# A change to a kernel

A Trainium2 kernel in raw Bass. Each change is traced through the code before it is run; then its result is given, and at the end why.

## The inputs

From the reference program:

~~~python
D_MODEL = 1024
BATCH = 1
SEQ = 256
DEPTH = 1
CHUNK = 64
GLA_HEADS = 4
GLA_DK = 64
GLA_DV = 128
GLA_GATE_RANK = 16
GLA_TAU = 16.0
ATT_HEADS = 8
ATT_DH = 64
IDX_HEADS = 8
IDX_DH = 32
TOPK_MAX = 256
Q_BLOCK = CHUNK
REL_BUCKETS = 32
REL_MAX_DIST = 128
N_GROUPS = 4
EXPERTS_PER_GROUP = 8
N_EXPERTS = N_GROUPS * EXPERTS_PER_GROUP
EXPERT_TOPK = 2
D_EXPERT = 128
EPS = 1e-6
GLA_QK_W = GLA_HEADS * GLA_DK
GLA_V_W = GLA_HEADS * GLA_DV
ATT_W = ATT_HEADS * ATT_DH
IDX_Q_W = IDX_HEADS * IDX_DH
SPLITS = (GLA_QK_W, GLA_QK_W, GLA_V_W, GLA_V_W, GLA_GATE_RANK, ATT_W, ATT_W, ATT_W, IDX_Q_W, IDX_DH, IDX_HEADS, D_MODEL, D_MODEL)
D_IN = 2 * GLA_QK_W + 2 * GLA_V_W + GLA_GATE_RANK + 3 * ATT_W + IDX_Q_W + IDX_DH + IDX_HEADS + 2 * D_MODEL
HEAD_DIM = 64
N_HEADS_FOX = 8
N_HEADS_DIL = 8
D_FOX = N_HEADS_FOX * HEAD_DIM
D_DIL = N_HEADS_DIL * HEAD_DIM
D_MIX = D_FOX + D_DIL
D_PROJ = 3 * D_FOX + 3 * D_DIL + N_HEADS_FOX
BLOCK = 128
ROPE_THETA = 10000.0
NEG = -1e30
def setup_inputs(seed=0):
    out = dict(first_inputs(seed))
    for name, value in second_inputs(seed + 1).items():
        if name != "x":
            out[name + "_2"] = value
    return out
def setup_inputs(seed=0):
    import zlib
    import numpy as np
    out = dict(_drawn_inputs(seed))
    spreads = {}
    factors = {'g_gla': 3.052,
     'g_q': 8.0,
     'g_k': 4.145,
     'b_re': 8.0,
     'q_norm_fox_2': 4.034,
     'q_norm_dil_2': 3.678,
     'k_norm_dil_2': 3.412,
     'out_norm_fox_2': 10.774,
     'out_norm_dil_2': 11.099,
     'b_router_group_2': 15.439,
     'b_router_expert_2': 27.009,
     'norm_ffn_2': 5.396}
    for name, (base, spread) in spreads.items():
        noise = np.random.default_rng([zlib.crc32(name.encode()), seed]).standard_normal(out[name].shape)
        drawn = base * np.exp(spread * noise) if base else spread * noise
        out[name] = jnp.asarray(drawn.astype(out[name].dtype))
    for name, factor in factors.items():
        out[name] = (out[name] * factor).astype(out[name].dtype)
    return out
~~~

## The kernel

This version passes the check below. Parts that the changes do not touch are left out, as marked.

~~~python
from contextlib import ExitStack
import numpy as np
import concourse.bass as bass
from concourse import mybir
F32 = mybir.dt.float32
I32 = mybir.dt.int32
ALU = mybir.AluOpType
ACT = mybir.ActivationFunctionType
AX = mybir.AxisListType
P = 128
T, D = 256, 1024
TT = T // P
# ... lines 13 to 20 left out
NE, NG, EPG = 32, 4, 8
NR_COLS = NG + NE
F1, F2 = 128, 512
EPS = 1e-6
NEG = -1e30
PICKED = -3e38
NEVER = 3e38
SLOTS = 32
NOWHERE = 4 * T
EG = 4
NGRP = NE // EG
RING = 6
SLOT = 4096
QA, KA, VA, RA, AL, QB, KB, VB, QI, KI, WI, GA, GB = (
    0, 256, 512, 1024, 1536, 1552, 2064, 2576, 3088, 3344, 3376, 3384, 4408)
R_MIX, R_FFN, R_MIX2, R_FFN2, R_OFOX, R_ODIL, R_GLA, R_GQ, R_GK, R_FQ, R_FK = (
    0, 8, 16, 24, 32, 36, 40, 41, 42, 43, 44)
NROWS = 45
C_ID, C_AFTER, C_BEFORE, C_ONES, C_UPTO, C_IOTA, C_CHUNK, C_COS, C_SIN, C_TOK, C_FOLD, C_ADM = (
# ... lines 40 to 45 left out
def shape_constants():
    c = np.zeros((P, NCONST1), np.float32)
    i, j = np.arange(P)[:, None], np.arange(P)[None, :]
    c[:, C_ID:C_ID + P] = i == j
    c[:, C_AFTER:C_AFTER + P] = (i > j) & (i // CHUNK == j // CHUNK)
# ... lines 51 to 57 stand in the diff
    inv = (1.0 / np.power(np.float32(10000.0), np.arange(0, DH, 2, dtype=np.float32) / np.float32(DH))).astype(np.float32)
    t, s = np.arange(T)[:, None], np.arange(T)[None, :]
    ang = np.arange(T, dtype=np.float32)[:, None] * inv[None, :]
    def tiles(a):
        return a.reshape(TT, P, -1).transpose(1, 0, 2).reshape(P, -1)
    c[:, C_COS:C_COS + TT * 32] = tiles(np.cos(ang))
    c[:, C_SIN:C_SIN + TT * 32] = tiles(np.sin(ang))
    c[:, C_ADM:C_ADM + TT * T] = tiles(np.where(s < (t // CHUNK + 1) * CHUNK, 0.0, NEG))
    c2 = np.zeros((P, NCONST2), np.float32)
# ... lines 67 to 82 left out
def program(nc, a, out):
    with ExitStack() as ctx:
# ... lines 85 to 90 left out
        x_sb = xx[:, 0:TT * D].rearrange("p (t d) -> p t d", t=TT)
        xnT = xx[:, TT * D:SLOT].rearrange("p (k t) -> p k t", k=KD)
# ... lines 93 to 96 left out
        b_route = sb("b_route", [P, 2, NR_COLS])
# ... lines 98 to 101 left out
        posm = sb("posm", [P, TT, NE + 2 * EG])
# ... lines 103 to 167 left out
        junk = kb3(12, TT, D)
        lg = kb(20, TT * NR_COLS).rearrange("p (t n) -> p t n", t=TT)
        sel = kb(21, TT * NE).rearrange("p (t n) -> p t n", t=TT)
        route_g = kb(22, TT * 2 * 16).rearrange("p (t i n) -> p t i n", t=TT, i=2)
        route_e = kb(23, TT * 2 * 40).rearrange("p (t i n) -> p t i n", t=TT, i=2)
        route_m = kb(24, TT * 2 * 8).rearrange("p (t i n) -> p t i n", t=TT, i=2)
        route_t = kb(25, TT * NG).rearrange("p (t n) -> p t n", t=TT)
        rows = kb(72, P)
        ps = ctx.enter_context(nc.psum_tensor("ps", [P, 8 * 512], F32))
        def bank(b, n=512, o=0):
            return ps[:, b * 512 + o:b * 512 + o + n]
# ... lines 179 to 205 left out
        s_sq = sem("norm_sums")
        s_ms = sem("means")
        s_rt = sem("roots")
        s_xs = sem("norm_scaled")
        s_rs = sem("norm_factors")
        s_ntp = sem("norm_transposed")
        s_nev_a = sem("norm_evacuated_by_act")
# ... lines 213 to 255 left out
        s_fo = sem("forget_product_out")
# ... lines 257 to 265 left out
        s_xn = sem("residual_added")
# ... lines 267 to 274 left out
        s_rl = sem("router_logits")
        s_rexp_in = sem("router_exp_in")
        s_rexp = sem("router_exp")
        s_sel = sem("routed")
        s_cnt = sem("expert_counts")
        s_pos = sem("route_positions")
# ... lines 281 to 306 left out
        ident = const[:, C_ID:C_ID + P]
        ones = const[:, C_ONES:C_ONES + P]
# ... lines 309 to 343 left out
        def _(sp):
            sp.dma_start(const[:, C_ID:C_ID + P], a["shape_const"][:, C_ID:C_ID + P]).then_inc(s_id, 16)
            for tt in range(TT):
                sp.dma_start(x_sb[:, tt, :], a["x"][0][tt * P:(tt + 1) * P, :]).then_inc((s_x, s_x1)[tt], 16)
# ... lines 348 to 436 left out
            sp.wait_ge(s_pos, 2)
# ... lines 438 to 448 left out
                sp.reg_load(rounds[1], nround[0:1, 1:2])
                sp.reg_mov(first[1], 0)
            for n in range(2):
# ... lines 452 to 459 stand in the diff
        x_rstd = stat[:, 174:176]
        m8 = stat[:, 112:120]
        m16 = stat[:, 112:128].rearrange("p (t n) -> p t n", t=TT)
# ... lines 463 to 496 left out
        for b, (wg, we, bg, be) in enumerate((("w_rg", "w_re", "b_rg", "b_re"),
# ... lines 498 to 508 left out
            SMALL.append((b_route[:, b, 0:NG], a[bg][0].partition_broadcast(P)))
            SMALL.append((b_route[:, b, NG:], eb.partition_broadcast(P)))
        SMALL.append((w_fa[:, :, 0:AH], a["w_in_2"][0][:, 6 * 512:].rearrange("(p k) n -> p k n", p=P)))
        SMALL.append((b_fa[:, :], a["b_forget_2"][0].partition_broadcast(P)))
        SMALL.append((g_dil[:, 0, :], a["q_norm_dil_2"][0].partition_broadcast(P)))
        SMALL.append((g_dil[:, 1, :], a["k_norm_dil_2"][0].partition_broadcast(P)))
        N_SMALL = 16 * len(SMALL)
        NTP0 = (0, 4, 12, 16)
# ... lines 517 to 522 stand in the diff
            elif m % 2 == 1:
                eng.wait_ge(s_xn, 2 * (m - 1) + 2 * tt + 2)
            else:
                eng.wait_ge(s_fin_a, tt + 1)
                eng.wait_ge(s_fin_d, tt + 1)
        @block.gpsimd
        def _(pool):
# ... lines 530 to 539 left out
            for tt in range(TT):
                nk = P * (tt + 1)
                pool.wait_ge(s_mask, tt + 1)
                pool.tensor_tensor(bm[tt], bm[tt], pick_mask[:, tt:tt + 1, 0:nk].broadcast_to([P, AH, nk]),
                                   ALU.add).then_inc(s_bm, 1)
# ... lines 545 to 598 left out
        def _(act):
            act.dma_start(gcol[:, 0:KD], a["g_mix"][0].rearrange("(p k) -> p k", p=P)).then_inc(s_gain, 16)
            def root(n):
                act.wait_ge(s_ms, n)
                act.activation(st_r, st_a, ACT.Sqrt).then_inc(s_rt, 1)
            def warm_root(i):
                act.activation(warm[:, 1 + i:2 + i], warm[:, 0:1], ACT.Sqrt)
            def out_sums(i, tt, normalised):
                act.wait_ge(s_on, normalised)
                act.activation(junk_o[i][:, tt, :], o_tm[i][:, tt, :], ACT.Square,
                               accum_out=st_a[:, 2 * i + tt:2 * i + tt + 1]).then_inc(s_osq, 1)
# ... lines 610 to 614 left out
            def both_attentions():
                for i in range(8 + 1):
                    if i < 8:
                        tt, m = PAIRS[i]
                        nk = NKV[tt]
                        for e in range(2):
# ... lines 621 to 623 left out
                            act.activation(p, p, ACT.Exp, scale=-1.0, bias=negmax[:, c:c + 1],
                                           accum_out=rsum[:, c:c + 1]).then_inc(s_fex, 1)
                    if i >= 1:
# ... lines 627 to 631 left out
                        act.activation(two(f_probT[w % 2], nw), two(bank(0), nw), ACT.Copy).then_inc(s_fpT, 1)
                    if i < 8:
                        for e in range(2):
# ... lines 635 to 637 left out
                            act.activation(p, p, ACT.Exp, scale=-1.0, bias=d_negmax[:, c:c + 1],
                                           accum_out=d_rsum[:, c:c + 1]).then_inc(s_dex, 1)
# ... lines 640 to 642 left out
            def norm(m, row):
# ... lines 644 to 648 left out
                def squares():
                    for tt in range(TT):
                        x_ready(act, m, tt)
                        act.activation((junk if m == 0 else junk2)[:, tt, :], x_sb[:, tt, :], ACT.Square,
                                       accum_out=st_a[:, tt:tt + 1]).then_inc(s_sq, 1)
                if m == 0:
                    squares()
                    root(ROOTS["x0"])
                act.wait_ge(s_gain, 16)
                for k in (4, 5, 6, 7) if m == 0 else (0, 1, 4, 5):
                    act.wait_ge(s_ntp, NTP0[m] + k // 2 + 1)
                    act.activation((x_T if m == 0 else xnT)[:, k, :], bank(norm_bank(m) + k // 2, T, (k % 2) * T), ACT.Copy,
                                   scale=gcol[:, row + k:row + k + 1]).then_inc(s_nev_a, 1)
                if m > 0:
                    squares()
                    root(ROOTS[f"x{m}"])
# ... lines 665 to 679 stand in the diff
                if m == 1:
                    for tt in range(TT):
                        act.wait_ge(s_xs, 3 + tt)
                        act.dma_start(xs_dram[tt * P:(tt + 1) * P, :], xs[:, tt, :]).then_inc(s_xd, 16)
            def sparse_attention():
                for i in range(8 + 1):
                    if i < 8:
                        tt, m = PAIRS[i]
                        nk = NKV[tt]
                        for e in range(2):
# ... lines 690 to 692 left out
                            act.activation(p, p, ACT.Exp, scale=-1.0, bias=negmax[:, c:c + 1],
                                           accum_out=rsum[:, c:c + 1]).then_inc(s_ex, 1)
                    if i >= 1:
# ... lines 696 to 699 left out
                        act.activation(two(probT, nw), two(bank(2 * (i % 2)), nw), ACT.Copy).then_inc(s_pT, 1)
            def moe(b):
# ... lines 702 to 706 left out
                def group(n, half):
# ... lines 708 to 710 left out
                    act.activation(pick_T[half], bank(5, T), ACT.Copy).then_inc(s_pkT[0], 1)
                    act.wait_ge(s_ht[0], n1)
                    act.activation(hid[:, 0, :], bank(4, P), ACT.Copy).then_inc(s_hid[0], 1)
                    act.wait_ge(s_y[0], n1)
                    act.activation(y_sb[:, 0:512], bank(4), ACT.Copy).then_inc(s_ysb_a[0], 1)
                def group2(n):
                    for j in range(EG):
                        u1 = act.snap(n * EG + (j + 1))
                        gate(u1, j)
                        if j == 0:
                            act.wait_ge(s_ptp[1], act.snap(n + 1))
                            act.wait_ge(s_scat, act.snap(n * EG + 2))
                            act.activation(pick_T2[:, 0:2 * T], bank(4), ACT.Copy).then_inc(s_pkT[1], 1)
# ... lines 724 to 732 left out
                if b == 0:
                    for tt in range(TT):
                        act.wait_ge(s_last, 2 * tt + 1)
                        act.activation(x_sb[:, tt, 0:512], bank(2 * tt), ACT.Copy).then_inc(s_fin_a, 1)
                else:
                    for n in range(2):
                        act.wait_ge(s_last, 5 + 2 * n)
                        act.activation(x_quarter(2 * n), bank_quarter(2 * n), ACT.Copy).then_inc(s_fin_a, 1)
# ... lines 741 to 745 left out
            act.activation(q_tm[:, 0, :], bank(2), ACT.Copy, scale=x_rstd[:, 0:1]).then_inc(s_pev_a, 1)
# ... lines 747 to 751 left out
            act.activation(idx_tm[:, 0, 384:400], bank(6, GRANK, 296), ACT.Copy).then_inc(s_itm, 1)
            act.wait_ge(s_itp, 1)
            act.activation(qiT, tiles4(6, 2), ACT.Copy).then_inc(s_pev_a, 1)
            for n, dst in ((CH_KB, k_tm), (CH_VB, v_tm)):
                act.wait_ge(s_proj, n + 1)
                act.activation(dst[:, 0, :], bank(2 * (n % 2)), ACT.Copy).then_inc(s_pev_a, 1)
# ... lines 758 to 766 left out
            act.activation(qaT, tiles4(0, 2), ACT.Copy, scale=GDK ** -0.5).then_inc(s_pev_a, 1)
# ... lines 768 to 774 left out
            act.dma_start(scratch.rearrange("h (c i) n -> (h c) i n", i=AH),
                          rel_row[:, :].unsqueeze(1).broadcast_to([P, AH, 512])).then_inc(s_rel_dram, 16)
            act.wait_ge(s_proj, CH_VA + 1)
            act.activation(va[:, 0, :], bank(2), ACT.Copy).then_inc(s_pev_a, 1)
# ... lines 779 to 784 left out
            for n in range(3):
# ... lines 786 to 788 left out
                if n == 0:
                    act.wait_ge(s_go, 1)
                    for i in range(2):
                        act.activation(og.rearrange("p t (n i e) -> p t n i e", n=2, i=2)[:, :, :, i],
                                       bank(6 + i).rearrange("p (t n e) -> p t n e", t=TT, n=2),
                                       ACT.Copy).then_inc(s_gog, 1)
                    root(ROOTS["gla"])
                if n == 1:
                    act.wait_ge(s_gtp, 1)
                    act.activation(gla_T, tiles4(4), ACT.Copy, scale=gcol[:, R_GLA:R_GLA + 1]).then_inc(s_gT, 1)
            act.wait_ge(s_mask, 2)
            act.wait_ge(s_htp, 1)
            act.activation(qT, tiles4(4), ACT.Copy, scale=gcol[:, R_GQ:R_GQ + 1]).then_inc(s_hT_a, 1)
            sparse_attention()
            act.wait_ge(s_otp, 1)
            act.activation(att_T, tiles4(4), ACT.Copy).then_inc(s_oT, 1)
# ... lines 805 to 807 left out
            act.wait_ge(s_rexp_in, 1)
            act.activation(lg, lg, ACT.Exp).then_inc(s_rexp, 1)
            moe(0)
# ... lines 811 to 817 stand in the diff
                if n == 0:
                    act.wait_ge(s_fz, 2)
                    act.activation(f_l, f_z, ACT.Abs).then_inc(s_fe, 1)
# ... lines 821 to 824 left out
                if n == 1:
                    act.wait_ge(s_fc, 1)
                    act.wait_ge(s_clr, 64)
                    for p0, e in ((96, 0), (32, 1)):
                        act.activation(aug_l2[p0:p0 + AH, e],
                                       bank(4, T)[p0:p0 + AH].unsqueeze(1).broadcast_to([AH, AH // 2, T]),
                                       ACT.Copy).then_inc(s_aug, 1)
# ... lines 832 to 841 left out
            act.activation(q2T, tiles4(4), ACT.Copy).then_inc(s_hT_a, 1)
            act.wait_ge(s_proj, CH_BG + 6)
            act.activation(v2_tm[:, 0, :], bank(2), ACT.Copy, scale=x_rstd[:, 0:1]).then_inc(s_pev_a, 1)
# ... lines 845 to 856 left out
            act.activation(lg, lg, ACT.Exp).then_inc(s_rexp, 1)
            moe(1)
        @block.vector
        def _(dve):
            done = [0]
            def step(ins):
                done[0] += 1
                ins.then_inc(s_dve, 1)
                dve.wait_ge(s_dve, done[0])
            def note(ins):
                done[0] += 1
                ins.then_inc(s_dve, 1)
            def rstd(name, n, width):
                dve.tensor_scalar(st_a, st_a, 4.0 / width, 4 * EPS, ALU.mult, ALU.add).then_inc(s_ms, 1)
                dve.wait_ge(s_rt, ROOTS[name])
                dve.wait_ge(s_ms, ROOTS[name])
                step(dve.reciprocal(st_y, st_r))
                step(dve.tensor_tensor(st_z, st_a, st_y, ALU.mult))
                step(dve.scalar_tensor_tensor(out=st_z, in0=st_z, scalar=-1.0, in1=st_y, op0=ALU.mult, op1=ALU.mult))
                step(dve.scalar_tensor_tensor(out=st_y, in0=st_z, scalar=3.0, in1=st_y, op0=ALU.add, op1=ALU.mult))
            def norm(m, row):
                if m == 0:
                    dve.wait_ge(s_gain, 16)
                    for k in range(4):
                        dve.wait_ge(s_ntp, k // 2 + 1)
                        dve.tensor_scalar(x_T[:, k, :], bank(norm_bank(0) + k // 2, T, (k % 2) * T),
                                          gcol[:, row + k:row + k + 1], None, ALU.mult).then_inc(s_nev_d, 1)
                    dve.wait_ge(s_sq, 2)
# ... lines 885 to 889 left out
                    dve.tensor_copy(x_rstd, st_y[:, 0:TT]).then_inc(s_diag, 1)
# ... lines 891 to 893 left out
                    for k in (0, 4):
                        dve.tensor_tensor(xnT[:, k:k + 4, :], x_T[:, k:k + 4, :],
                                          bank(5, T).unsqueeze(1).broadcast_to([P, 4, T]), ALU.mult).then_inc(s_xs, 1)
# ... lines 897 to 900 left out
                for k in (2, 3, 6, 7):
                    dve.wait_ge(s_ntp, NTP0[m] + k // 2 + 1)
                    dve.tensor_scalar(xnT[:, k, :], bank(norm_bank(m) + k // 2, T, (k % 2) * T), gcol[:, row + k:row + k + 1], None,
                                      ALU.mult).then_inc(s_nev_d, 1)
                if m > 0:
# ... lines 906 to 924 stand in the diff
                rstd(name, g, n)
                xv = x.rearrange("p (g n) -> p g n", n=n)
                return dve.tensor_tensor(xv, xv, st_y[:, 0:g].unsqueeze(2).broadcast_to([P, g, n]), ALU.mult)
            def sparse_attention(beside):
                for i in range(8):
# ... lines 930 to 934 left out
                    for e in range(2):
                        c = 8 * tt + 2 * m + e
                        dve.tensor_tensor_reduce(out=prob[i % 2][:, e * T:e * T + nk], in0=bank(4 + e, nk),
                                                 in1=bm[tt][:, 2 * m + e, :], scale=-1.0, scalar=NEVER, op0=ALU.add,
                                                 op1=ALU.min, accum_out=negmax[:, c:c + 1]).then_inc(s_lg, 1)
# ... lines 940 to 968 left out
            def both_attentions():
                for i in range(8):
# ... lines 971 to 975 left out
                    for e in range(2):
                        c = 8 * tt + 2 * m + e
                        dve.tensor_tensor_reduce(out=f_prob[i % 2][:, e * T:e * T + nk], in0=bank(4, nk, e * T),
                                                 in1=const2[:, C2_CAUSAL + tt * T:C2_CAUSAL + tt * T + nk], scale=-1.0,
                                                 scalar=NEVER, op0=ALU.add, op1=ALU.min,
                                                 accum_out=negmax[:, c:c + 1]).then_inc(s_flg, 1)
# ... lines 982 to 986 left out
                    for e in range(2):
                        c = 8 * tt + 2 * m + e
                        dve.tensor_tensor_reduce(out=d_prob[i % 2][:, e * T:e * T + nk], in0=bank(5 + e, nk),
                                                 in1=const2[:, C2_DILMASK + tt * T:C2_DILMASK + tt * T + nk],
                                                 scale=-1.0, scalar=NEVER, op0=ALU.add, op1=ALU.min,
                                                 accum_out=d_negmax[:, c:c + 1]).then_inc(s_dlg, 1)
                    if i == 4:
                        dve.wait_ge(s_proj, CH_BG + 7)
                        dve.tensor_scalar(v2_tm[:, 1, :], bank(3), x_rstd[:, 1:2], None, ALU.mult).then_inc(s_pev_d, 1)
# ... lines 996 to 1000 left out
            def pick_slots(b, c0, i=0):
                shape = [P, TT, EG, SLOTS]
                iota = const[:, C_IOTA:C_IOTA + SLOTS].unsqueeze(1).unsqueeze(1).broadcast_to(shape)
                dve.tensor_tensor(picks[i].rearrange("p t (j s) -> p t j s", j=EG),
                                  posm[:, :, group_columns(c0)].unsqueeze(3).broadcast_to(shape), iota,
                                  ALU.is_equal).then_inc(s_pick[b], 1)
            def weigh_slots(b, c0, picked, i=0):
# ... lines 1008 to 1019 left out
                dve.tensor_tensor(pick_w.rearrange("p t (j s) -> p t j s", j=EG),
                                  picks[i].rearrange("p t (j s) -> p t j s", j=EG),
                                  comb[:, :, group_columns(c0)].unsqueeze(3).broadcast_to(shape),
                                  ALU.mult).then_inc(s_pw, 1)
            def clear_route(b):
                if b == 0:
                    dve.sem_inc(s_pkT[b], 1)
                    dve.sem_inc(s_ysb_a[b], 1)
                    dve.sem_inc(s_ysb_d[b], 1)
                note(dve.memset(route_g[:, :, :, :], NEG))
# ... lines 1030 to 1074 stand in the diff
                step(dve.tensor_reduce(st_a[:, TT:2 * TT], comb[:, :, 0:NE], AX.X, ALU.add))
                step(dve.tensor_tensor(st_a[:, 0:TT], st_a[:, 0:TT], st_a[:, TT:2 * TT], ALU.mult))
                step(dve.reciprocal(st_a[:, 0:TT], st_a[:, 0:TT]))
                step(dve.tensor_tensor(comb[:, :, 0:NE], comb[:, :, 0:NE],
                                       st_a[:, 0:TT].unsqueeze(2).broadcast_to([P, TT, NE]), ALU.mult))
                step(dve.tensor_copy(comb[:, :, NE:], comb[:, :, 0:EG]))
# ... lines 1081 to 1086 stand in the diff
                dve.tensor_copy(nround[0:1, b:b + 1], st_a[0:1, 5:6]).then_inc(s_rounds, 1)
                if b == 0:
                    pick_slots(0, EG, 1)
            def moe(b):
                row = (R_FFN, R_FFN2)[b]
# ... lines 1092 to 1108 left out
                def group(n, r, c_next, half):
# ... lines 1110 to 1114 left out
                    dve.tensor_scalar(token[:, half:half + 1], bank(7, 1, T), float(NOWHERE), None,
                                      ALU.add).then_inc(s_tok, 1)
# ... lines 1117 to 1139 left out
                with dve.Fori(0, rounds) as r:
# ... lines 1141 to 1151 left out
                    dve.tensor_scalar(posm[:, :, :], posm[:, :, :], -float(SLOTS), None,
                                      ALU.add).then_inc(s_posm[b], 1)
                    dve.wait_ge(s_rounds, b + 1)
                    dve.reg_load(rounds, nround[0:1, b:b + 1])
                if b == 0:
                    for tt in range(TT):
                        dve.wait_ge(s_last, 2 * tt + 2)
                        dve.tensor_copy(x_sb[:, tt, 512:1024], bank(2 * tt + 1)).then_inc(s_fin_d, 1)
# ... lines 1160 to 1173 left out
            dve.tensor_scalar(q_tm[:, 1, :], bank(3), x_rstd[:, 1:2], None, ALU.mult).then_inc(s_pev_d, 1)
# ... lines 1175 to 1211 left out
            dve.tensor_copy(rel_rep[:, :].rearrange("p (h c) -> p h c", h=AH),
                            rel_b[:, :].unsqueeze(2).broadcast_to([32, AH, P // AH])).then_inc(s_rep, 1)
# ... lines 1214 to 1236 left out
            group_norm("dsa", arena[:, 0:2048], xs[:, :, :].rearrange("p a b -> p (a b)"), 32, DH).then_inc(s_hn, 1)
# ... lines 1238 to 1277 left out
            for n in range(4):
# ... lines 1279 to 1284 left out
                dve.tensor_tensor(mixT[:, 2 * n:2 * n + 2, :], mixT[:, 2 * n:2 * n + 2, :], gb,
                                  ALU.add).then_inc(s_mix, 1)
            clear_route(0)
            for n, (half, tt) in enumerate(OUT_ORDER):
                xv = x_sb[:, tt, half * 512:half * 512 + 512]
                dve.wait_ge(s_wo, n + 1)
# ... lines 1291 to 1298 stand in the diff
            dve.wait_ge(s_f, 2)
            for tt in range(TT):
                dve.scalar_tensor_tensor(out=f_z[:, tt * AH:(tt + 1) * AH], in0=bank(5, AH, tt * AH),
                                         scalar=x_rstd[:, tt:tt + 1], in1=b_fa[:, :], op0=ALU.mult,
                                         op1=ALU.add).then_inc(s_fz, 1)
            for n, dst in enumerate((q2_tm, k2_tm, q_tm, k_tm, v_tm)):
# ... lines 1305 to 1311 left out
                if n == 1:
# ... lines 1313 to 1320 left out
                    group_norm("dil", arena[:, 20 * 256:28 * 256], kb(12, 2048), 32, DH).then_inc(s_dn, 1)
                if n == 3:
# ... lines 1323 to 1325 left out
                    group_norm("fox", arena[:, 0:2048], kb(12, 2048), 32, DH).then_inc(s_hn, 1)
# ... lines 1327 to 1336 left out
            def add_product(n, i, tt, half, done):
                xv = x_sb[:, tt, half * 512:half * 512 + 512]
                dve.wait_ge(s_wo, 4 + n)
                dve.scalar_tensor_tensor(out=xv, in0=bank(BRANCH_BANK[(i, tt)][half]),
                                         scalar=st_y[:, 2 * i + tt:2 * i + tt + 1], in1=xv, op0=ALU.mult,
                                         op1=ALU.add).then_inc(done, 1)
# ... lines 1343 to 1345 left out
            add_product(1, FOX, 0, 0, s_fo)
            add_product(2, FOX, 0, 1, s_fo)
            forget_outputs(1)
            dilated_outputs(1)
            dve.wait_ge(s_fo, 2)
            add_product(3, DIL, 0, 0, s_xn)
            add_product(4, DIL, 0, 1, s_xn)
            dve.wait_ge(s_osq, 4)
            rstd("out1", 4, AW)
# ... lines 1355 to 1367 stand in the diff
        def _(pe):
            read = [0]
            def mm(dst, w, x, start, stop):
                ins = pe.matmul(dst, w, x, start=start, stop=stop, skip_group_check=True)
                if read[0]:
                    ins.then_inc(s_used, read[0])
                    read[0] = 0
                    return None
                return ins
# ... lines 1377 to 1385 left out
            def transposes(m_count, src, b0, sem_done, every):
                for m in range(m_count):
                    for tt in range(TT):
                        ins = pe.transpose(bank(b0 + m // 2, P, (m % 2) * T + tt * P), src(m, tt), ident)
                        if read[0]:
                            ins.then_inc(s_used, read[0])
# ... lines 1392 to 1394 left out
            def norm(m):
                if m == 0:
                    pe.wait_ge(s_id, 16)
                    for tt in range(TT):
                        x_ready(pe, 0, tt)
                        for k in range(KD):
                            ins = pe.transpose(bank(norm_bank(0) + k // 2, P, (k % 2) * T + tt * P),
                                               x_sb[:, tt, :].rearrange("p (i k) -> p k i", k=KD)[:, k, :], ident)
                            if tt == 1 and k % 2 == 1:
                                ins.then_inc(s_ntp, 1)
                    return
                for tt in range(TT):
                    x_ready(pe, m, tt)
                    for k in range(KD):
                        ins = pe.transpose(bank(norm_bank(m) + k // 2, P, (k % 2) * T + tt * P),
                                           x_sb[:, tt, :].rearrange("p (i k) -> p k i", k=KD)[:, k, :], ident)
                        if tt == 1 and k % 2 == 1:
                            ins.then_inc(s_ntp, 1)
# ... lines 1413 to 1419 stand in the diff
                        read[0] = 0
                    if k % 2 == 1:
                        ins.then_inc(s_ntp, 1)
            def normed_tile(m, tt, k):
                pe.wait_ge((s_nev_a, s_nev_d)[k // 2 % 2], NEV0[m] + 4 * tt + 2 * (k // 4) + k % 2 + 1)
            def router(b, tt):
                for k in range(KD):
                    normed_tile(2 * b + 1, tt, k)
                    if k == 0:
# ... lines 1429 to 1436 stand in the diff
                for tt in range(TT):
                    if tt == 1 and between:
                        between()
                    for k in range(KD):
                        ins = mm(bank(b0 + tt), xnT[:, k, tt * P:(tt + 1) * P], w[:, k, :], k == 0, k == KD - 1)
                ins.then_inc(s_proj, 1)
                read[0] += 1
# ... lines 1444 to 1558 left out
            def out_product(w0, q, src):
                for n, (half, tt) in enumerate(OUT_ORDER):
                    if n < 2:
                        arrived(w0 + half, q)
                    w = slot3(w0 + half, KD, 512)
# ... lines 1564 to 1596 stand in the diff
                rounds = pe.alloc_register(f"pe_rounds{b}")
                done = pe.alloc_register(f"pe_done{b}")
                pe.reg_mov(rounds, 1)
                pe.reg_mov(done, 0)
# ... lines 1601 to 1629 left out
                def gathered_rows(half, q):
                    pe.wait_ge(s_row[half], val(q * 16))
                    for k in range(KD):
                        ins = pe.transpose(bank(6 + k // 4, P, (k % 4) * P), xg_tm[half][:, k * P:(k + 1) * P], ident)
                        if read[0]:
                            ins.then_inc(s_used, read[0])
# ... lines 1636 to 1658 left out
                def group(n, c, q, half, nth=0):
# ... lines 1660 to 1686 left out
                    pe.transpose(bank(4, P), hid_tm[:, 0], ident).then_inc(s_ht[0], 1)
# ... lines 1688 to 2023 left out
            branch_transposes(FOX, 1)
            pe.wait_ge(s_on, 6)
            branch_transposes(DIL, 1)
# ... lines 2027 to 2041 stand in the diff
         "w_out", "g_ffn", "w_rg", "b_rg", "w_re", "b_re", "w_gate", "w_up", "w_down", "norm_mix_2", "w_in_2",
         "b_forget_2", "q_norm_fox_2", "k_norm_fox_2", "q_norm_dil_2", "k_norm_dil_2", "out_norm_fox_2",
         "out_norm_dil_2", "w_out_2", "norm_ffn_2", "w_router_group_2", "b_router_group_2", "w_router_expert_2",
         "b_router_expert_2", "w_gate_2", "w_up_2", "w_down_2")
def kernel(**inputs):
# ... lines 2047 to 2049 left out
    arrays = {n: np.ascontiguousarray(inputs[n]) for n in NAMES}
# ... lines 2051 to 2057 left out
~~~

## The check

Each version is built for the chip and then run in the instruction-level simulator with its race detector on. The run must end, and the outputs must be finite and agree with the reference within bounds. A version can fail by a data race, a semaphore race, a deadlock, NaN or inf, wrong values, a read of memory that it has not written, or a refusal by the build. The simulator fills memory that was never written with NaN and refuses most reads of bytes that still belong to an earlier tile.

## Change 1, to the kernel above

~~~diff
--- before.py
+++ after.py
@@ -51,7 +51,7 @@
     c[:, C_BEFORE:C_BEFORE + P] = i < j
     c[:, C_ONES:C_ONES + P] = 1.0
     c[:, C_UPTO:C_UPTO + P] = i <= j
-    c[:, C_IOTA:C_IOTA + SLOTS] = np.arange(SLOTS)
+    c[:, C_IOTA:C_IOTA + SLOTS] = 1 + np.arange(SLOTS)
     c[:, C_FOLD:C_FOLD + AH] = i % 32 == np.arange(AH)[None, :]
     c[:, C_CHUNK:C_CHUNK + 2] = i // CHUNK == np.arange(2)[None, :]
     c[:, C_TOK:C_TOK + TT] = i + P * np.arange(TT)[None, :] - NOWHERE
@@ -452,8 +452,9 @@
                 sp.wait_ge(s_fin_d, 3 + n)
                 sp.dma_start(out_quarter(2 * n + 1), x_quarter(2 * n + 1)).then_inc(s_out, 16)
             sp.wait_ge(s_out, 64)
-        ROOTS = {"x0": 1, "dsa": 2, "gla": 3, "x1": 4, "x2": 5, "dil": 6, "fox": 7, "out0": 8, "out1": 9,
-                 "x3": 10}
+        ROOTS = {"x0": 1, "dsa": 2, "gla": 3, ("x1", 0): 4, ("x1", 1): 5, "x2": 6, "dil": 7, "fox": 8, "out0": 9,
+                 "out1": 10, ("x3", 0): 11, ("x3", 1): 12}
+        FACTORS = {("x1", 0): 1, ("x1", 1): 2, "x2": 3, ("x3", 0): 4, ("x3", 1): 5}
         st_a, st_r, st_y, st_z = stat[:, 0:32], stat[:, 32:64], stat[:, 64:96], stat[:, 224:256]
         w_idx = stat[:, 96:112]
         warm = stat[:, 168:174]
@@ -517,6 +518,14 @@
         NEV0 = (0, 4, 12, 16)
         def norm_bank(m):
             return 4
+        def tile_place(m, tt, k):
+            if (m, tt) == (3, 0):
+                return bank((0, 2)[k // 2 % 2], P, (2 * (k // 4) + k % 2) * P)
+            return bank(norm_bank(m) + k // 2, P, (k % 2) * T + tt * P)
+        def tile_written(m, tt, k):
+            return NTP0[m] + 4 * tt + (3 + k // 2 % 2 if (m, tt) == (3, 0) else k // 2 + 1)
+        def tile_stat(v, tt):
+            return v[:, 16 + tt:17 + tt]
         def x_ready(eng, m, tt):
             if m == 0:
                 eng.wait_ge((s_x, s_x1)[tt], 16)
@@ -665,15 +674,17 @@
             def norm_by_tile(m, row):
                 for tt in range(TT):
                     x_ready(act, m, tt)
-                    act.activation(junk[:, tt, :], x_sb[:, tt, :], ACT.Square, accum_out=st_a[:, tt:tt + 1]).then_inc(s_sq, 1)
+                    act.activation(junk[:, tt, :], x_sb[:, tt, :], ACT.Square,
+                                   accum_out=tile_stat(st_a, tt)).then_inc(s_sq, 1)
                     for k in (0, 1, 4, 5):
-                        act.wait_ge(s_ntp, NTP0[m] + 4 * tt + k // 2 + 1)
-                        act.activation(xnT[:, k, tt * P:(tt + 1) * P],
-                                       bank(norm_bank(m) + k // 2, P, (k % 2) * T + tt * P), ACT.Copy,
+                        act.wait_ge(s_ntp, tile_written(m, tt, k))
+                        act.activation(xnT[:, k, tt * P:(tt + 1) * P], tile_place(m, tt, k), ACT.Copy,
                                        scale=gcol[:, row + k:row + k + 1]).then_inc(s_nev_a, 1)
-                root(ROOTS[f"x{m}"])
-                act.wait_ge(s_rs, m)
+                        if k == 1:
+                            act.wait_ge(s_ms, ROOTS[f"x{m}", tt])
+                            act.activation(tile_stat(st_r, tt), tile_stat(st_a, tt), ACT.Sqrt).then_inc(s_rt, 1)
                 for tt in range(TT):
+                    act.wait_ge(s_rs, FACTORS[f"x{m}", tt])
                     act.activation(xs[:, tt, :].rearrange("p (k i) -> p i k", k=KD),
                                    x_sb[:, tt, :].rearrange("p (i k) -> p i k", k=KD), ACT.Copy,
                                    scale=x_rstd[:, tt:tt + 1]).then_inc(s_xs, 1)
@@ -811,7 +822,7 @@
             norm(2, R_MIX2)
             act.wait_ge(s_f, 1)
             act.activation(f_parts, bank(2, T), ACT.Copy).then_inc(s_fpe, 1)
-            act.wait_ge(s_rs, 2)
+            act.wait_ge(s_rs, FACTORS["x2"])
             for n, dst in enumerate((q2_tm, k2_tm, q_tm, k_tm, v_tm)):
                 act.wait_ge(s_proj, CH_BG + n + 1)
                 act.activation(dst[:, 0, :], bank(2 * (n % 2)), ACT.Copy, scale=x_rstd[:, 0:1]).then_inc(s_pev_a, 1)
@@ -906,19 +917,27 @@
                     dve.wait_ge(s_sq, 2 * m + 2)
                     rstd(f"x{m}", TT, D)
                     dve.tensor_copy(x_rstd, st_y[:, 0:TT]).then_inc(s_rs, 1)
-                    dve.wait_ge(s_rs, m)
+                    dve.wait_ge(s_rs, FACTORS[f"x{m}"])
             def norm_tile(m, row, tt):
                 dve.wait_ge(s_xn, 2 * (m - 1) + 2 * tt + 2)
                 for k in (2, 3, 6, 7):
-                    dve.wait_ge(s_ntp, NTP0[m] + 4 * tt + k // 2 + 1)
-                    dve.tensor_scalar(xnT[:, k, tt * P:(tt + 1) * P],
-                                      bank(norm_bank(m) + k // 2, P, (k % 2) * T + tt * P),
+                    if k == 6:
+                        a = tile_stat(st_a, tt)
+                        dve.wait_ge(s_sq, 2 * m + tt + 1)
+                        dve.tensor_scalar(a, a, 4.0 / D, 4 * EPS, ALU.mult, ALU.add).then_inc(s_ms, 1)
+                    dve.wait_ge(s_ntp, tile_written(m, tt, k))
+                    dve.tensor_scalar(xnT[:, k, tt * P:(tt + 1) * P], tile_place(m, tt, k),
                                       gcol[:, row + k:row + k + 1], None, ALU.mult).then_inc(s_nev_d, 1)
-            def norm_factors(m):
-                dve.wait_ge(s_sq, 2 * m + 2)
-                rstd(f"x{m}", TT, D)
-                dve.tensor_copy(x_rstd, st_y[:, 0:TT]).then_inc(s_rs, 1)
-                dve.wait_ge(s_rs, m)
+            def norm_factors(m, tt):
+                a, r, y, z = [tile_stat(v, tt) for v in (st_a, st_r, st_y, st_z)]
+                dve.wait_ge(s_rt, ROOTS[f"x{m}", tt])
+                dve.wait_ge(s_ms, ROOTS[f"x{m}", tt])
+                step(dve.reciprocal(y, r))
+                step(dve.tensor_tensor(z, a, y, ALU.mult))
+                step(dve.scalar_tensor_tensor(out=z, in0=z, scalar=-1.0, in1=y, op0=ALU.mult, op1=ALU.mult))
+                dve.scalar_tensor_tensor(out=x_rstd[:, tt:tt + 1], in0=z, scalar=3.0, in1=y, op0=ALU.add,
+                                         op1=ALU.mult).then_inc(s_rs, 1)
+                dve.wait_ge(s_rs, FACTORS[f"x{m}", tt])
             def group_norm(name, x, sq, g, n):
                 step(dve.tensor_tensor(sq, x, x, ALU.mult))
                 step(dve.tensor_reduce(st_a[:, 0:g], sq.rearrange("p (g n) -> p g n", n=n), AX.X, ALU.add))
@@ -1030,45 +1049,41 @@
                 note(dve.memset(route_e[:, :, :, :], NEVER))
                 step(dve.memset(route_m[:, :, :, :], NEVER))
                 step(dve.memset(route_g[:, :, 0, 8:15], NEVER))
+            def route_tile(b, tt):
+                gl, gr, el, er = [v[:, tt, i, :] for v in (route_g, route_e) for i in range(2)]
+                mg, me = route_m[:, tt, 0, :], route_m[:, tt, 1, :]
+                m_tile, g_off = m16[:, tt, :], route_t[:, tt, 0:NG]
+                dve.wait_ge(s_rl, 2 * b + tt + 1)
+                step(dve.scalar_tensor_tensor(out=lg[:, tt, :], in0=bank(4, NR_COLS, tt * NR_COLS),
+                                              scalar=x_rstd[:, tt:tt + 1], in1=b_route[:, b, :], op0=ALU.mult,
+                                              op1=ALU.add))
+                step(dve.tensor_copy(gl[:, 0:NG], lg[:, tt, 0:NG]))
+                step(dve.max(m_tile, gl[:, 0:8]))
+                step(dve.tensor_copy(mg[:, 0:1], m_tile[:, 0:1]))
+                step(dve.match_replace(gr, mg, gl, PICKED))
+                step(dve.tensor_scalar(g_off, gr[:, 0:NG], PICKED, NEG, ALU.not_equal, ALU.mult))
+                step(dve.tensor_tensor(el[:, 0:NE].rearrange("p (g e) -> p g e", g=NG),
+                                       lg[:, tt, NG:].rearrange("p (g e) -> p g e", g=NG),
+                                       g_off.unsqueeze(2).broadcast_to([P, NG, EPG]), ALU.add))
+                step(dve.max(m_tile, el[:, 0:NE]))
+                step(dve.tensor_copy(me[:, 0:2], m_tile[:, 0:2]))
+                step(dve.match_replace(er, me, el, PICKED))
+                dve.tensor_scalar(sel[:, tt, :], er[:, 0:NE], PICKED, None, ALU.is_equal).then_inc(s_sel, 1)
             def route(b):
-                gl, gr, el, er = route_g[:, :, 0, :], route_g[:, :, 1, :], route_e[:, :, 0, :], route_e[:, :, 1, :]
+                el = route_e[:, :, 0, :]
                 mg, me = route_m[:, :, 0, :], route_m[:, :, 1, :]
-                dve.wait_ge(s_rl, b + 1)
-                for tt in range(TT):
-                    step(dve.scalar_tensor_tensor(out=lg[:, tt, :], in0=bank(4, NR_COLS, tt * NR_COLS),
-                                                  scalar=x_rstd[:, tt:tt + 1], in1=b_route[:, b, :], op0=ALU.mult,
-                                                  op1=ALU.add))
-                step(dve.tensor_copy(gl[:, :, 0:NG], lg[:, :, 0:NG]))
-                note(dve.max(m16[:, 0, :], gl[:, 0, 0:8]))
-                step(dve.max(m16[:, 1, :], gl[:, 1, 0:8]))
-                step(dve.tensor_copy(mg[:, :, 0:1], m16[:, :, 0:1]))
-                note(dve.match_replace(gr[:, 0, :], mg[:, 0, :], gl[:, 0, :], PICKED))
-                step(dve.match_replace(gr[:, 1, :], mg[:, 1, :], gl[:, 1, :], PICKED))
-                g_off = route_t[:, :, 0:NG]
-                step(dve.tensor_scalar(g_off, gr[:, :, 0:NG], PICKED, -NEG, ALU.is_equal, ALU.mult))
-                step(dve.tensor_scalar(g_off, g_off, NEG, None, ALU.add))
-                step(dve.tensor_tensor(el[:, :, 0:NE].rearrange("p t (g e) -> p t g e", g=NG),
-                                       lg[:, :, NG:].rearrange("p t (g e) -> p t g e", g=NG),
-                                       g_off.unsqueeze(3).broadcast_to([P, TT, NG, EPG]), ALU.add))
-                note(dve.max(m16[:, 0, :], el[:, 0, 0:NE]))
-                step(dve.max(m16[:, 1, :], el[:, 1, 0:NE]))
-                step(dve.tensor_copy(me[:, :, 0:2], m16[:, :, 0:2]))
-                note(dve.match_replace(er[:, 0, :], me[:, 0, :], el[:, 0, :], PICKED))
-                step(dve.match_replace(er[:, 1, :], me[:, 1, :], el[:, 1, :], PICKED))
-                dve.tensor_scalar(sel, er[:, :, 0:NE], PICKED, None, ALU.is_equal).then_inc(s_sel, 1)
                 step(dve.tensor_tensor(lg[:, :, 0:NG], lg[:, :, 0:NG], mg[:, :, 0:1].broadcast_to([P, TT, NG]),
                                        ALU.subtract))
                 dve.tensor_tensor(lg[:, :, NG:], el[:, :, 0:NE], me[:, :, 0:1].broadcast_to([P, TT, NE]),
                                   ALU.subtract).then_inc(s_rexp_in, 1)
-                dve.wait_ge(s_sel, b + 1)
+                dve.wait_ge(s_sel, 2 * b + 2)
                 dve.wait_ge(s_pos, b + 1)
                 step(dve.scalar_tensor_tensor(out=posm[:, :, 0:NE],
                                               in0=bank(5, TT * NE).rearrange("p (t n) -> p t n", t=TT), scalar=1.0,
                                               in1=sel, op0=ALU.add, op1=ALU.mult))
-                step(dve.tensor_scalar(posm[:, :, 0:NE], posm[:, :, 0:NE], -1.0, None, ALU.add))
+                pick_slots(b, 0)
                 step(dve.tensor_scalar(posm[:, :, NE:], posm[:, :, 0:2 * EG], -float(SLOTS), None, ALU.add))
                 dve.sem_inc(s_posm[b], 1)
-                pick_slots(b, 0)
                 dve.wait_ge(s_rexp, b + 1)
                 step(dve.tensor_reduce(st_a[:, 0:TT], lg[:, :, 0:NG], AX.X, ALU.add))
                 step(dve.tensor_tensor(comb[:, :, 0:NE], lg[:, :, NG:], sel, ALU.mult))
@@ -1081,6 +1096,7 @@
                 dve.wait_ge(s_cnt, b + 1)
                 weigh_slots(b, 0, 1)
                 step(dve.tensor_reduce(st_a[0:1, 4:5], bank(4, NE)[0:1], AX.X, ALU.max))
+                step(dve.tensor_scalar(st_a[0:1, 4:5], st_a[0:1, 4:5], float(SLOTS), None, ALU.add))
                 step(dve.tensor_scalar(st_a[0:1, 8:16], const[0:1, C_IOTA:C_IOTA + T // SLOTS], float(SLOTS),
                                        st_a[0:1, 4:5], ALU.mult, ALU.is_lt))
                 step(dve.tensor_reduce(st_a[0:1, 5:6], st_a[0:1, 8:16], AX.X, ALU.add))
@@ -1291,8 +1307,11 @@
                 dve.tensor_tensor(xv, bank(2 * tt + half), xv, ALU.add).then_inc(s_xn, 1)
                 if n == 2:
                     norm_tile(1, R_FFN, 0)
+                    norm_factors(1, 0)
+                    route_tile(0, 0)
             norm_tile(1, R_FFN, 1)
-            norm_factors(1)
+            norm_factors(1, 1)
+            route_tile(0, 1)
             route(0)
             moe(0)
             norm(2, R_MIX2)
@@ -1355,13 +1374,16 @@
             dve.sem_inc(s_orf, 1)
             clear_route(1)
             add_product(5, FOX, 1, 0, s_fo)
+            norm_tile(3, R_FFN2, 0)
+            norm_factors(3, 0)
             add_product(6, FOX, 1, 1, s_fo)
             dve.wait_ge(s_fo, 4)
             add_product(7, DIL, 1, 0, s_xn)
-            norm_tile(3, R_FFN2, 0)
+            route_tile(1, 0)
             add_product(8, DIL, 1, 1, s_xn)
             norm_tile(3, R_FFN2, 1)
-            norm_factors(3)
+            norm_factors(3, 1)
+            route_tile(1, 1)
             route(1)
             moe(1)
         @block.tensor
@@ -1413,7 +1435,7 @@
             def norm_tile(m, tt):
                 x_ready(pe, m, tt)
                 for k in range(KD):
-                    ins = pe.transpose(bank(norm_bank(m) + k // 2, P, (k % 2) * T + tt * P),
+                    ins = pe.transpose(tile_place(m, tt, k),
                                        x_sb[:, tt, :].rearrange("p (i k) -> p k i", k=KD)[:, k, :], ident)
                     if read[0]:
                         ins.then_inc(s_used, read[0])
@@ -1429,8 +1451,10 @@
                         normed_tile(2 * b + 1, tt, 1)
                     ins = mm(bank(4, NR_COLS, tt * NR_COLS), xnT[:, k, tt * P:(tt + 1) * P], w_route[b][:, k, :],
                              k == 0, k == KD - 1)
-                if tt == 1:
-                    ins.then_inc(s_rl, 1)
+                ins.then_inc(s_rl, 1)
+            def open_accumulator(b, half, tt):
+                pe.wait_ge(s_xn, 4 * b + 2 * tt + half + 1)
+                mm(bank(2 * tt + half), ident, x_sb[:, tt, half * 512:half * 512 + 512], True, False)
             def normed(m, k):
                 pe.wait_ge((s_nev_a, s_nev_d)[k // 2 % 2], NEV0[m] + 2 * (k // 4) + k % 2 + 1)
             def tm_chunk(w, b0, between=None):
@@ -1564,33 +1588,33 @@
                     for k in range(KD):
                         if n == 0 and k % 2 == 0:
                             pe.wait_ge(s_mix, 4 + k // 2 + 1)
+                        if (n, k) == (3, 2):
+                            router(0, 0)
                         ins = mm(bank(2 * tt + half), src[:, k, tt * P:(tt + 1) * P], w[:, k, :], k == 0,
                                  k == KD - 1)
                     ins.then_inc(s_wo, 1)
                     read[0] += n >= 2
                     if n == 2:
                         norm_tile(1, 0)
-                router(0, 0)
+                open_accumulator(0, 0, 0)
                 norm_tile(1, 1)
             def moe(b, q_base):
-                def open_accumulator(half, tt):
-                    pe.wait_ge(s_xn, 4 * b + 2 * tt + half + 1)
-                    mm(bank(2 * tt + half), ident, x_sb[:, tt, half * 512:half * 512 + 512], True, False)
                 router(b, 1)
                 if b == 0:
-                    open_accumulator(0, 0)
-                    open_accumulator(1, 0)
-                    open_accumulator(0, 1)
-                    open_accumulator(1, 1)
+                    open_accumulator(0, 1, 0)
+                    open_accumulator(0, 0, 1)
+                    open_accumulator(0, 1, 1)
                 else:
                     for part in range(4):
                         mm(bank(part), ident, x_sb[:, :, part * T:(part + 1) * T], True, False)
-                pe.wait_ge(s_sel, b + 1)
                 before = const[:, C_BEFORE:C_BEFORE + P]
                 pe.wait_ge(s_nev_a, NEV0[2 * b + 1] + 8)
                 pe.wait_ge(s_nev_d, NEV0[2 * b + 1] + 8)
-                mm(bank(5, 2 * NE), before, sel[:, :, :], True, False)
-                mm(bank(5, NE, NE), ones, sel[:, 0, :], False, True).then_inc(s_pos, 1)
+                pe.wait_ge(s_sel, 2 * b + 1)
+                mm(bank(5, NE), before, sel[:, 0, :], True, True)
+                mm(bank(5, NE, NE), ones, sel[:, 0, :], True, False)
+                pe.wait_ge(s_sel, 2 * b + 2)
+                mm(bank(5, NE, NE), before, sel[:, 1, :], False, True).then_inc(s_pos, 1)
                 mm(bank(4, NE), ones, sel[:, 0, :], True, False)
                 mm(bank(4, NE), ones, sel[:, 1, :], False, True).then_inc(s_cnt, 1)
                 pe.wait_ge(s_xs, 2 * b + 4)
@@ -2027,15 +2051,14 @@
             branch_product(DIL, 0, 1, w_dil)
             pe.wait_ge(s_fo, 2)
             branch_product(FOX, 1, 0, w_fox)
+            norm_tile(3, 0)
             branch_product(FOX, 1, 1, w_fox)
             read[0] += 1
             branch_product(DIL, 1, 0, w_dil)
-            pe.wait_ge(s_fo, 4)
-            norm_tile(3, 0)
+            router(1, 0)
             branch_product(DIL, 1, 1, w_dil)
-            router(1, 0)
+            read[0] += 1
             norm_tile(3, 1)
-            read[0] += 1
             moe(1, q1)
 CONSTS = ("shape_const", "shape_const2", "shape_onehot", "shape_heads")
 NAMES = ("x", "g_mix", "w_in", "w_alpha2", "b_alpha", "g_gla", "w_br_gla", "g_q", "g_k", "rel_bias", "w_br_att",
~~~

### Trace

1. The hunks, in order:
   - `C_IOTA` becomes 1..32.
   - `ROOTS` gets one entry per tile for x1 and x3. `FACTORS` renumbers `s_rs`.
   - New helpers: `tile_place` (m=3, tt=0 goes to banks 0 and 2), `tile_written` (`s_ntp` counts), `tile_stat` (stat columns 16, 17).
   - ACT `norm_by_tile`: a square root per tile after k=1, and `s_rs` per tile.
   - ACT x2: waits for `FACTORS["x2"]`.
   - DVE: `norm_tile` forms the mean before k=6; `norm_factors(m, tt)` works on one column.
   - `route` is split into `route_tile` and the rest. `posm` becomes one-based, and `pick_slots` moves up.
   - Round count: adds 32 to the maximum.
   - DVE schedule: factors and routing of tile 0 run between the residual adds.
   - PE: `s_rl` per tile; `router(0, 0)` inside product n=3; `open_accumulator` moved; position products split; `norm_tile(3, 0)` and `router(1, 0)` moved; the `s_fo` 4 wait removed.

2. Slots. `posm = (bank5 + 1) * sel` gives rank+1 for a chosen token and 0 otherwise. Iota 1..32 matches ranks 0..31, and 0 matches nothing. A later round subtracts 32: rank 32 is 33-32=1, and an unchosen token is -32. The copied columns are `posm[:, :, 0:2 * EG] - 32`, which is the next round. `pick_slots(b, 0)` follows a `step`, so `posm` has landed. Rounds: 32(1+i) < max+32 is 32i < max, for i=0..7, as before; the added `step` lands before its pointer read. The printed users of `C_IOTA` agree.

3. Group mask. `PICKED, NEG, ALU.not_equal, ALU.mult` gives 0 for the picked group and -1e30 elsewhere, equal to the old pair of instructions. `gl, gr, el, er` unpack as route_g 0, 1 and route_e 0, 1. Every dependent instruction is a `step`; the last writes `sel` and raises `s_sel`, which `route` awaits at 2b+2 before using it. The values stand.

4. Root counts. DVE raises `s_ms`: x0 1, dsa 2, gla 3, tile 0 4, tile 1 5, x2 6, dil 7, fox 8, out0 9, out1 10, x3 tiles 11 and 12. These match `ROOTS`. `s_rs` goes 1, 2 for x1, 3 for x2, 4, 5 for x3, as `FACTORS` says. `s_sq` waits `2 * m + tt + 1` are 3, 4 and 7, 8; x2 still waits for 6.

5. Does `norm_factors(3, 0)` spoil `st_y[:, 2*i+tt]`, which products 6 to 8 still read? Those are columns 0..3; the new scratch is column 16 of the four 32-wide strips. Routing uses 0:4, 4:5, 5:6 and 8:16. Disjoint. The arithmetic equals `rstd`: a=4ms, y=1/(2 sqrt ms), z=-1, (3-1)y. `x_rstd` is awaited through `s_rs` by ACT and by DVE itself.

6. Could ACT's Square for x3 write column 16 while `rstd("out1")` still reads all 32 columns of `st_a`? `x_ready(act, 3, 0)` asks for `s_xn` 6, raised before that `rstd`, so this wait alone does not order them. `dve.sem_inc(s_orf, 1)` stands after the `rstd`; its waiter is left out. The old Square wrote columns 0 and 1, inside the same 32-column reads, so moving the column leaves the ordering need unchanged, and no printed line removes a wait from ACT. No fault can be shown here.

7. First block, by hand. PE: products n=0..2, `norm_tile(1, 0)` into banks 4..7 with `s_ntp` 5..8. ACT squares, evacuates k=0,1, waits `s_ms` 4. DVE evacuates k=2,3, waits `s_sq` 3, raises `s_ms` 4, evacuates 6,7. ACT roots, then does 4,5. PE runs n=3 k=0,1 in the remaining product bank, then `router(0, 0)`, which needs all eight tiles and has them. DVE takes `s_rt` 4, then `s_rl` 1, then the last add on `s_wo` 4. No cycle.

8. Bank 4 in that stretch. Router columns 0:36 overwrite k=0, but `normed_tile` for k=0 and k=1 comes first, and bank 4 holds only these. While DVE reads the logits, PE works in the n=3 bank and in bank 0; `norm_tile(1, 1)` waits for `s_xn` 4, issued after `route_tile(0, 0)` on DVE. `open_accumulator(0, 0, 0)` waits `s_xn` 1, so bank 0 was read. The remaining three calls wait 2, 3, 4. The engines stay apart by bank, which is the Trainium skill's rule on PSUM collisions.

9. Second block. `tile_place(3, 0, k)`: k=0,1,4,5 in bank 0 at columns 0, 128, 256, 384; k=2,3,6,7 in bank 2. PE raises `s_ntp` 17..20 after k=1,3,5,7. ACT waits 19, after the last write to bank 0; DVE waits 20, after the last to bank 2. No read meets a PE write there.

10. Are banks 0 and 2 free? `x_ready(pe, 3, 0)` gives `s_xn` 6, so products 1 to 4 have been read. `BRANCH_BANK` is left out. The old order wrote banks 4..7 after DIL 1,0 and before its add was required, and ran DIL 1,1 before any wait for their evacuation, so the DIL tile 1 pair lies outside 4..7; whether it is 1 and 3 is not printed.

11. Removed `pe.wait_ge(s_fo, 4)`: it guarded banks 4..7. Now `norm_tile(3, 1)` is first to write all of them, and it needs `s_xn` 8, behind product 6. `router(1, 0)` touches bank 4; its `s_nev_d` wait follows add 5, but not add 6. Should the FOX half 1 sit in bank 4, that would matter; this map too is unseen. `route_tile(1, 0)` reads bank 4 while PE runs DIL 1,1, outside 4..7.

12. Waits in this block: add 5 needs `s_wo` 9; factors need ACT's root 11; add 6 `s_wo` 10, add 7 11, all issued before `router(1, 0)`; add 8 12, after it. PE asks only for `s_nev_*` already produced before add 6. It flows.

13. Position products: `before x sel0` closes in columns 0:32; `ones x sel0` starts in 32:64, clearing bits but not data, as the Trainium skill states in "PSUM"; `before x sel1` accumulates, then raises `s_pos`. Tile 1 gets offset plus rank. The total is unchanged.

14. `s_used`: `read[0]` of n=3 goes to the accumulator matmul; that of DIL 1,1 to the first transpose of `norm_tile(3, 1)`. The final matmul of each group still returns an instruction.

15. Early writes to `lg`, `sel`, `route_t` in kb 20, 21, 25 occur while a product reads its source; that layout is unprinted. `clear_route` and `junk[:, 0, :]` already occupy kb 22..24 and 12..15 then.

16. No printed line yields a fault. The riskiest new access is the tile in banks 0 and 2; `eng.wait_ge(s_xn, 2 * (m - 1) + 2 * tt + 2)` together with the counts 19 and 20 closes the printed part. The remaining doubt is the unseen bank map. The forecast is a pass.

Verdict before the run: it passes the check (chance of passing: 80 in 100).

### Result

The version passed the check. It also gave the right result on a Trainium2 chip.

## Why change 1 passed

A near version failed with a data race:

~~~text
PsumBankConflict: PSUM bank conflict (core 0): Activation READ(ps) and the earlier PE WRITE(ps) both use PSUM bank 0, partitions 0-31, and nothing orders them: the earlier instruction is PE instruction #1649 and engine Activation is only synchronized with PE instructions through #1645.
Prior Instruction I-4165 :  PE Matmult out=[dt.float32@ps_set+384:[[4096, 128], [1, 128]]] in=[dt.float32@const_set:[[812, 128], [1, 128]], dt.float32@xx_set+5:[[4096, 128], [8, 128]]] start_tensor_calc=True stop_tensor_calc=True is_transpose=True tile_size=(128, 128) tile_position=(0, 0)  update:S[norm_transposed]++1
[cut]
~~~

From that version to this one (the hunks that bear on the fault; 3 others are left out):

~~~diff
--- before.py
+++ after.py
@@ -523,4 +523,6 @@
                 return bank((0, 2)[k // 2 % 2], P, (2 * (k // 4) + k % 2) * P)
             return bank(norm_bank(m) + k // 2, P, (k % 2) * T + tt * P)
+        def tile_written(m, tt, k):
+            return NTP0[m] + 4 * tt + (3 + k // 2 % 2 if (m, tt) == (3, 0) else k // 2 + 1)
         def tile_stat(v, tt):
             return v[:, 16 + tt:17 + tt]
@@ -676,9 +678,10 @@
                                    accum_out=tile_stat(st_a, tt)).then_inc(s_sq, 1)
                     for k in (0, 1, 4, 5):
-                        act.wait_ge(s_ntp, NTP0[m] + 4 * tt + k // 2 + 1)
+                        act.wait_ge(s_ntp, tile_written(m, tt, k))
                         act.activation(xnT[:, k, tt * P:(tt + 1) * P], tile_place(m, tt, k), ACT.Copy,
                                        scale=gcol[:, row + k:row + k + 1]).then_inc(s_nev_a, 1)
-                    act.wait_ge(s_ms, ROOTS[f"x{m}", tt])
-                    act.activation(tile_stat(st_r, tt), tile_stat(st_a, tt), ACT.Sqrt).then_inc(s_rt, 1)
+                        if k == 1:
+                            act.wait_ge(s_ms, ROOTS[f"x{m}", tt])
+                            act.activation(tile_stat(st_r, tt), tile_stat(st_a, tt), ACT.Sqrt).then_inc(s_rt, 1)
                 for tt in range(TT):
                     act.wait_ge(s_rs, FACTORS[f"x{m}", tt])
@@ -919,11 +922,13 @@
                 dve.wait_ge(s_xn, 2 * (m - 1) + 2 * tt + 2)
                 for k in (2, 3, 6, 7):
-                    dve.wait_ge(s_ntp, NTP0[m] + 4 * tt + k // 2 + 1)
+                    if k == 6:
+                        a = tile_stat(st_a, tt)
+                        dve.wait_ge(s_sq, 2 * m + tt + 1)
+                        dve.tensor_scalar(a, a, 4.0 / D, 4 * EPS, ALU.mult, ALU.add).then_inc(s_ms, 1)
+                    dve.wait_ge(s_ntp, tile_written(m, tt, k))
                     dve.tensor_scalar(xnT[:, k, tt * P:(tt + 1) * P], tile_place(m, tt, k),
                                       gcol[:, row + k:row + k + 1], None, ALU.mult).then_inc(s_nev_d, 1)
             def norm_factors(m, tt):
                 a, r, y, z = [tile_stat(v, tt) for v in (st_a, st_r, st_y, st_z)]
-                dve.wait_ge(s_sq, 2 * m + tt + 1)
-                dve.tensor_scalar(a, a, 4.0 / D, 4 * EPS, ALU.mult, ALU.add).then_inc(s_ms, 1)
                 dve.wait_ge(s_rt, ROOTS[f"x{m}", tt])
                 dve.wait_ge(s_ms, ROOTS[f"x{m}", tt])
~~~

The easiest place to break is the first tile of the last norm. `tile_place` puts it in banks 0 and 2: k=0, 1, 4, 5 share bank 0 and k=2, 3, 6, 7 share bank 2. PE raises `s_ntp` after each odd k, so with `NTP0[3]` = 16 the counts 17 to 20 follow k=1, 3, 5, 7. `tile_written` gives 19 for bank 0 and 20 for bank 2, after the last transpose into each.

The near version waited `NTP0[m] + 4 * tt + k // 2 + 1`, which is 17 for ACT at k=0 and 1. Its message names an Activation read of bank 0 and PE instruction #1649, a transpose to `ps_set+384`. Column 384 is k=5's place, `(2 * 1 + 1) * P`, and the message's `xx_set+5` is the same k. ACT was synchronized only through #1645, four transposes earlier, which is k=1. So ACT could read k=0 or 1 while PE still wrote bank 0.

The deciding rule is in the message and on the skill page on PSUM: two engines on one bank and quadrant need an order, even at different columns. DVE's old wait of 18 at k=2 and 3 had the same gap in bank 2 (not run separately).

The trace in hindsight. Step 9 decided it: counts 19 and 20, each after the last write to its bank, are exactly what the near version lacked.

Step 12's counts are right, but "PE asks only for `s_nev_*` already produced before add 6" is false: `x_ready` also makes `norm_tile(3, 0)` and `norm_tile(3, 1)` wait for `s_xn` 6 and 8, and ACT's copies of k=4 and 5, issued after its root, are not ordered before add 6. Neither closes a cycle. Step 11's "Now `norm_tile(3, 1)` is first to write all of them" holds only for the four banks together: `router(1, 0)` writes bank 4 earlier, as the same step then says.

Steps 6, 10, 11 and 15 rested on left-out lines: the waiter of `s_orf`, `BRANCH_BANK`, and the `kb` layout. The pass settles those doubts for the simulator, and the chip's right result agrees, without showing which unseen line closes each one.

To carry over. When transposes are moved so that several share a PSUM bank in a new order, check that each reader's semaphore count follows the last write to that bank that does not itself wait for the read, and not only the write of the columns it reads.
